# A change to a kernel

A Trainium2 kernel in Tile for eight cores. Each change is traced through the code before it is run; then its result is given, and at the end why.

## The inputs

From the reference program:

~~~python
D_MODEL = 1024
BATCH = 1
SEQ = 512
DEPTH = 1
ATTN_HEADS = 8
HEAD_DIM = 64
ATTN_WIDTH = ATTN_HEADS * HEAD_DIM
IDX_HEADS = 8
IDX_DIM = 64
TOPK_MAX = 256
Q_BLOCK = 128
POOL_WINDOWS = (2, 4, 8, 16)
POOL_GROUPS = len(POOL_WINDOWS)
POOL_WIDTH = D_MODEL - ATTN_WIDTH
POOL_GROUP_DIM = POOL_WIDTH // POOL_GROUPS
REL_BUCKETS = 32
REL_MAX_DIST = 128
N_GROUPS = 4
EXPERTS_PER_GROUP = 8
N_EXPERTS = N_GROUPS * EXPERTS_PER_GROUP
TOP_K_INNER = 2
D_EXPERT = 256
LN_EPS = 1e-5
DEEPNORM_ALPHA = (2 * DEPTH) ** 0.25
DEEPNORM_BETA = (8 * DEPTH) ** -0.25
Q_OFF = 0
K_OFF = Q_OFF + ATTN_WIDTH
V_OFF = K_OFF + ATTN_WIDTH
IQ_OFF = V_OFF + ATTN_WIDTH
IK_OFF = IQ_OFF + IDX_HEADS * IDX_DIM
IW_OFF = IK_OFF + IDX_DIM
P_OFF = IW_OFF + IDX_HEADS
IN_WIDTH = P_OFF + POOL_WIDTH
kernel_name = 'hybrid_dsa_pool_hmoe_deepnorm'
_drawn_inputs = setup_float32
def setup_float32(seed: int = 0) -> dict:
    key = jax.random.key(0)
    ks = jax.random.split(key, 17)
    nrm = lambda k, shape, s: jax.random.normal(k, shape, jnp.float32) * s
    col_scale = jnp.ones((IN_WIDTH,), jnp.float32).at[V_OFF:IQ_OFF].set(DEEPNORM_BETA)
    return {
        'x': nrm(ks[0], (BATCH, SEQ, D_MODEL), 1.0),
        'w_in': nrm(ks[1], (DEPTH, D_MODEL, IN_WIDTH), D_MODEL ** -0.5) * col_scale,
        'w_pool': nrm(ks[2], (DEPTH, POOL_GROUPS, POOL_GROUP_DIM, POOL_GROUP_DIM), POOL_GROUP_DIM ** -0.5),
        'pool_scale': 1.0 + nrm(ks[3], (DEPTH, POOL_WIDTH), 0.05),
        'w_out': nrm(ks[4], (DEPTH, D_MODEL, D_MODEL), D_MODEL ** -0.5) * DEEPNORM_BETA,
        'rel_bias': nrm(ks[5], (REL_BUCKETS, ATTN_HEADS), 0.5),
        'ln1_g': 1.0 + nrm(ks[6], (DEPTH, D_MODEL), 0.05),
        'ln1_b': nrm(ks[7], (DEPTH, D_MODEL), 0.02),
        'w_r1': nrm(ks[8], (DEPTH, D_MODEL, N_GROUPS), D_MODEL ** -0.5),
        'b_r1': nrm(ks[9], (DEPTH, N_GROUPS), 0.01),
        'w_r2': nrm(ks[10], (DEPTH, D_MODEL, N_EXPERTS), D_MODEL ** -0.5),
        'b_r2': nrm(ks[11], (DEPTH, N_EXPERTS), 0.01),
        'w_gate': nrm(ks[12], (DEPTH, N_EXPERTS, D_MODEL, D_EXPERT), D_MODEL ** -0.5),
        'w_up': nrm(ks[13], (DEPTH, N_EXPERTS, D_MODEL, D_EXPERT), D_MODEL ** -0.5),
        'w_down': nrm(ks[14], (DEPTH, N_EXPERTS, D_EXPERT, D_MODEL), D_EXPERT ** -0.5) * DEEPNORM_BETA,
        'ln2_g': 1.0 + nrm(ks[15], (DEPTH, D_MODEL), 0.05),
        'ln2_b': nrm(ks[16], (DEPTH, D_MODEL), 0.02),
    }
def setup_float32(seed=0):
    import zlib
    import numpy as np
    out = dict(_drawn_inputs(seed))
    spreads = {}
    factors = {'pool_scale': 3.225, 'rel_bias': 2.778, 'b_r1': 29.891, 'b_r2': 8.0, 'ln2_b': 2.861}
    for name, (base, spread) in spreads.items():
        noise = np.random.default_rng([zlib.crc32(name.encode()), seed]).standard_normal(out[name].shape)
        drawn = base * np.exp(spread * noise) if base else spread * noise
        out[name] = __import__('jax').numpy.asarray(drawn.astype(out[name].dtype))
    for name, factor in factors.items():
        out[name] = (out[name] * factor).astype(out[name].dtype)
    return out
def setup_inputs():
    return {k: jnp.asarray(v).astype(jnp.bfloat16) for k, v in setup_float32(0).items()}
~~~

## The kernel

This version passes the check below.

~~~python
import math
from statistics import NormalDist
import ml_dtypes
import numpy as np
import concourse.bass as bass
from concourse import mybir
from concourse.libnrt import PhysicalAddress, get_dma_mask_from_physical, logical_to_physical_core_id
F = mybir.ActivationFunctionType
A = mybir.AluOpType
X = mybir.AxisListType.X
BF = mybir.dt.bfloat16
F32 = mybir.dt.float32
U32 = mybir.dt.uint32
I32 = mybir.dt.int32
ENG = mybir.EngineType
NEG = -1.0e30
LOW = -(2.0 ** 127)
ALPHA = 2.0 ** 0.25
EPS = 1e-5
GROUP = [list(range(8))]
CAP = 64
NIT = 4
def input_shard_spec():
    c = ("core_a", "core_b", "hbm")
    return {
        "x": (None, c, None),
        "w_gate": (None, c, None, None),
        "w_up": (None, c, None, None),
        "w_down": (None, c, None, None),
    }
def _rel_bucket(n):
    n = np.maximum(n, 0)
    nf = np.maximum(n, 1).astype(np.float32)
    large = 16 + (np.log(nf / np.float32(16)) / np.float32(math.log(8.0)) * np.float32(16)).astype(np.int32)
    large = np.minimum(large, 31)
    return np.where(n < 16, n, large)
def _consts():
    bf = ml_dtypes.bfloat16
    ident = np.eye(128, dtype=np.float32)
    jrev = np.zeros((128, 128), np.float32)
    dup = np.zeros((128, 128), np.float32)
    for a in range(2):
        for i in range(64):
            jrev[a * 64 + 63 - i, a * 64 + i] = 1.0
            dup[a * 64 + i, i] = dup[a * 64 + i, 64 + i] = 1.0
    strict = np.triu(np.ones((128, 128), np.float32), 1)
    strict -= 4096.0 * ident
    quad = np.tile(np.eye(32, dtype=np.float32), (4, 4)) / 1024.0
    sel = np.zeros((128, 2, 32), np.float32)
    for p in range(128):
        for h in range(2):
            sel[p, h, h * 16 + p % 16] = 1.0
    cbf = np.concatenate([jrev, strict, quad, sel.reshape(128, 64)], axis=1).astype(bf)
    m = np.arange(1024)
    dist = 511 - m
    oh = np.zeros((33, 1024), np.float32)
    b = _rel_bucket(dist)
    for i in range(1024):
        oh[b[i] if dist[i] >= 0 else 32, i] = 1.0
        if dist[i] >= 0:
            oh[31, i] -= 1.0
    band = np.zeros((8, 128, 3, 128), np.float32)
    row = np.zeros((8, 128, 27), np.float32)
    nd = NormalDist()
    for r in range(8):
        w = (2, 4, 8, 16)[r // 2]
        for o in range(128):
            for kind in range(3):
                cnt = min(o + 1, w) if kind == 0 else w
                for s in range(o - cnt + 1, o + 1):
                    if kind < 2 and s >= 0:
                        band[r, s, kind, o] += 1.0 / cnt
                    if kind == 2 and s < 0:
                        band[r, 128 + s, kind, o] += 1.0 / cnt
                if kind < 2:
                    band[r, o, kind, o] -= 1.0
        for i in range(128):
            q = 64 * r + i % 64
            row[r, i, 26] = q
            n = q + 1
            row[r, i, 10:26] = np.arange(16)
            if n <= 128:
                row[r, i, 0:4] = (0.0, 0.0, -1.0e29, n)
            else:
                row[r, i, 0:4] = (1.0, nd.inv_cdf(1.0 - 124.0 / n), 0.0, 128.0)
                z = nd.inv_cdf(1.0 - 124.0 / n)
                row[r, i, 4:4 + NIT] = 0.8 * 0.75 ** np.arange(NIT) / (n * nd.pdf(z))
    return (np.concatenate([ident, dup], axis=1).astype(bf), cbf, oh.astype(bf), band.reshape(8, 128, 384).astype(bf),
            row)
def kernel(tc, ins, outs):
    nc = tc.nc
    PE, V, S, G = nc.tensor, nc.vector, nc.scalar, nc.gpsimd
    id_np, cbf_np, oh_np, band_np, row_np = _consts()
    id_d = nc.inline_tensor(id_np, name="id_const")
    cbf_d = nc.inline_tensor(cbf_np, name="cbf_const")
    oh_d = nc.inline_tensor(oh_np, name="oh_const")
    band_d = nc.inline_tensor(band_np, name="band_const")
    row_d = nc.inline_tensor(row_np, name="row_const")
    tab_d = nc.dram_tensor("tab_scratch", [8, 1024], BF)
    win = ins["w_in"][0].rearrange("(k p) n -> p k n", p=128)
    wout = ins["w_out"][0].rearrange("(k p) n -> p k n", p=128)
    xs_in = ins["x"][0]
    out = outs[0][0]
    with tc.sbuf_pool(name="s", bufs=1) as sp, tc.psum_pool(name="p", bufs=1) as pp, tc.manual_schedule(
        engines={ENG.PE, ENG.Activation, ENG.DVE, ENG.SP}
    ):
        def sb(name, shape, dt=BF, tag=None):
            return sp.tile(shape, dt, name=name, tag=tag or name)
        def ps(shape, dt=F32, tag="b"):
            return pp.tile(shape, dt, name="bank", tag=tag, bufs={"b": 3, "L": 4, "w": 1}[tag])
        wz = sb("wz", [128, 512])
        V.memset(wz[:], 0.0)
        p_warm = ps([128, 512], tag="w")
        def warm(n, w=256):
            for _ in range(n * 512 // w):
                PE.matmul(p_warm[:, 0:w], lhsT=wz[:, 0:128], rhs=wz[:, 0:w], start=True, stop=True)
        def fill(n):
            for _ in range(n):
                PE.matmul(p_warm[:, 0:128], lhsT=wz[:, 0:128], rhs=wz[:, 0:128], start=True, stop=True)
        fill(21)
        xin = sb("xin", [64, 1024])
        idd = sb("idd", [128, 256])
        ident = idd[:, 0:128]
        dup = idd[:, 128:256]
        w_ik = sb("w_ik", [128, 8, 72])
        w_iq = sb("w_iq", [128, 8, 512])
        cbf = sb("cbf", [128, 448])
        cf = sb("cf", [128, 72], F32)
        ohc = sb("ohc", [33, 1024])
        rbx = sb("rbx", [33, 8])
        wk = sb("wk", [128, 8, 128])
        wq = sb("wq", [128, 8, 64])
        wvu = sb("wvu", [128, 8, 2, 64])
        caus = sb("caus", [128, 512])
        row = sb("row", [128, 27], F32)
        band = sb("band", [128, 3, 128])
        bias = sb("bias", [128, 4, 256])
        w_o = sb("w_o", [128, 8, 1024])
        xr = sb("xr", [128, 512])
        wpl = sb("wpl", [64, 8, 128])
        pscale = sb("pscale", [128, 4])
        psrow = sb("psrow", [1, 512])
        wr = sb("wr", [128, 2, 4, 40])
        wr1 = sb("wr1", [128, 2, 4, 4])
        wr2 = sb("wr2", [128, 2, 4, 32])
        br = sb("br", [1, 40])
        gb = sb("gb", [1, 2, 1024])
        gq = sb("gq", [128, 2, 256])
        wgu = sb("wgu", [128, 4, 2, 8, 256])
        wd = sb("wd", [128, 4, 2, 1024])
        loads = []
        def load(o, i, depth=3):
            d = nc.sync.dma_start(out=o, in_=i, allow_slow_non_contiguous=True)
            if len(loads) >= depth:
                tc.add_manual_dep(
                    d.ins, loads[-depth].ins.name,
                    mybir.DependencyInfo(mybir.DependencyClass.Sync, mybir.DependencyReason.DATA),
                    reason="bounded queue depth",
                )
            loads.append(d)
            return d
        def gated(d, gate):
            tc.add_manual_dep(
                d.ins, gate.ins.name,
                mybir.DependencyInfo(mybir.DependencyClass.Sync, mybir.DependencyReason.DATA),
                reason="exchange first",
            )
        V.memset(rbx[:], NEG)
        nc.sync.dma_start(out=xin[:], in_=xs_in[:, :])
        S.dma_start(out=idd[:], in_=id_d[:, :])
        load(w_ik[:], win[:, :, 2048:2120])
        load(w_iq[:, :, 0:256], win[:, :, 1536:1792])
        load(w_iq[:, 0:4, 256:512], win[:, 0:4, 1792:2048])
        load(w_iq[:, 4:8, 256:512], win[:, 4:8, 1792:2048])
        S.preload_act_table(F.Exp)
        S.dma_start(out=row[:], in_=row_d[bass.ds(S.partition_id(), 1), :, :].rearrange("o p f -> (o p) f"))
        pid = nc.sync.partition_id()
        jrev = cbf[:, 0:128]
        strict = cbf[:, 128:256]
        iota = cf[:, 0:64]
        thr = cf[:, 64:72]
        ones = sb("ones", [128, 128])
        onesf = sb("onesf", [1, 128], F32)
        pairm = sb("pairm", [128, 128], F32)
        quadm = sb("quadm", [128, 128], F32)
        kpos = sb("kpos", [128, 512], F32, tag="ind")
        G.memset(ones[:], 1.0)
        G.memset(onesf[:], 1.0)
        onec = sb("onec", [128, 1], F32)
        V.memset(onec[:], 1.0)
        halfc = sb("halfc", [128, 1], F32)
        V.memset(halfc[:], 0.5)
        nhalf = sb("nhalf", [128, 1], F32)
        V.memset(nhalf[:], -0.5)
        qblk = sb("qblk", [128, 4, 128])
        iqblk = sb("iqblk", [128, 4, 128])
        G.tensor_copy(xr[0:64, :], xin[:, 0:512])
        G.tensor_copy(xr[64:128, :], xin[:, 512:1024])
        G.memset(iqblk[:], 0.0)
        G.tensor_scalar(pairm[:], dup, 1.0 / 1024.0, None, op0=A.mult)
        G.memset(qblk[:], 0.0)
        G.iota(kpos[:], [[1, 512]], base=0, channel_multiplier=0, allow_small_or_imprecise_dtypes=True)
        epsr = sb("epsr", [1, 2], F32)
        V.memset(epsr[:], 0.0)
        V.memset(epsr[:, 1:2], EPS)
        top2 = sb("top2", [64, 8], F32)
        top1 = sb("top1", [64, 8], F32)
        V.memset(top2[:], 3.0e38)
        V.memset(top1[:], 3.0e38)
        V.memset(br[:], NEG)
        V.memset(wr[:], 0.0)
        xd = sb("xd", [128, 8, 2, 64])
        p_x = ps([128, 8, 64], BF)
        for k in range(8):
            PE.transpose(p_x[:, k, :], xin[:, k * 128:(k + 1) * 128], ident[0:64, 0:64])
        V.tensor_copy(xd[:, :, 0, :], p_x[:])
        xd_done = S.activation(xd[:, :, 1, :], p_x[:], F.Copy)
        S.dma_start(out=ohc[:], in_=oh_d[:, :])
        S.dma_start(out=rbx[0:32, :], in_=ins["rel_bias"][:, :])
        fill(8)
        ikT = sb("ikT", [128, 64])
        xA = sb("xA", [128, 8, 512])
        ikA = sb("ikA", [128, 512])
        ks = sb("ks", [128, 256])
        kA = sb("kA", [128, 8, 256])
        qs = sb("qs", [64, 512])
        qA = sb("qA", [64, 8, 64])
        vs = sb("vs", [128, 4, 64])
        us = sb("us", [128, 4, 64])
        vA = sb("vA", [128, 8, 256])
        pls = sb("pls", [64, 512])
        plA = sb("plA", [64, 8, 64])
        with tc.collective(
            replica_groups=GROUP, shared_outs=[ikA[:], xA[:], kA[:], qA[:], vA[:], plA[:]], sems=6
        ) as cc:
            s_ik, s_x, s_k, s_q, s_v, s_pl = cc.sems
            p_ik = ps([128, 64])
            for a in range(2):
                for k in range(8):
                    PE.matmul(p_ik[a * 64:a * 64 + 64, :], lhsT=w_ik[:, k, 0:64], rhs=xd[:, k, 0, :], start=(k == 0), stop=(k == 7))
            ik_done = V.tensor_copy(ikT[:], p_ik[:])
            pr2 = (pid // 2) * 128
            load(wk[:], win[:, :, bass.ds(pr2 + 512, 128)])
            load(wq[:], win[:, :, bass.ds(pid * 64, 64)])
            load(wvu[:, :, 0, :], win[:, :, bass.ds(pid * 64 + 1024, 64)])
            load(wvu[:, :, 1, :], win[:, :, bass.ds(pid * 64 + 2120, 64)])
            i1 = cc.remote_dma_broadcast_einops(ikA[:].rearrange("p (r f) -> p r f", r=8), ikT[:], remote_sem=s_ik, repeat="R p f -> S p R f")
            i2 = cc.remote_dma_broadcast_einops(
                xA[:].rearrange("p k (r f) -> p k r f", r=8), xd[:, :, 0, :], remote_sem=s_x, repeat="R p k f -> S p k R f")
            G.tensor_scalar(caus[:], kpos[:], row[:, 26:27], NEG, op0=A.is_gt, op1=A.mult)
            fill(8)
            def iq_mm(h, p_iq, k0, k1):
                for k in range(k0, k1):
                    for j in (2 * h, 2 * h + 1):
                        PE.matmul(p_iq[:, j - 2 * h, :], lhsT=w_iq[:, k, j * 128:(j + 1) * 128], rhs=xd[:, k, 0, :], start=(k == 0 and j == 2 * h), stop=(k == 7), skip_group_check=True)
            def iq_copy(h, p_iq):
                jj = slice(2 * h, 2 * h + 2)
                V.tensor_copy(iqblk[0:64, jj, 0:64], p_iq[0:64])
                return V.tensor_copy(iqblk[64:128, jj, 64:128], p_iq[64:128])
            p_iq = [ps([128, 2, 64], tag="L") for _ in range(2)]
            iq_mm(0, p_iq[0], 0, 8)
            iq_done = iq_copy(0, p_iq[0])
            p_iw = ps([128, 8])
            for k in range(8):
                PE.matmul(p_iw[:], lhsT=xd[:, k, :, :].rearrange("p a f -> p (a f)"), rhs=w_ik[:, k, 64:72], start=(k == 0), stop=(k == 7))
            iw = sb("iw", [128, 4], F32)
            for a in range(2):
                pr = slice(a * 64, a * 64 + 64)
                V.tensor_copy(iw[pr, :], p_iw[pr, :].rearrange("p (j a) -> p a j", a=2)[:, a, :])
            wdiag = sb("wdiag", [128, 4, 128])
            V.tensor_tensor(wdiag[:], dup.unsqueeze(1).to_broadcast([128, 4, 128]), iw[:].unsqueeze(2).to_broadcast([128, 4, 128]), op=A.mult)
            iq_mm(1, p_iq[1], 0, 4)
            fill(4)
            cc.wait_inc(s_ik, i1, acquire=[ikA[:]])
            relu = sb("relu", [128, 4, 512])
            def dots(j):
                p_d = ps([128, 512], tag="L")
                PE.matmul(p_d[:], lhsT=iqblk[:, j, :], rhs=ikA[:], start=True, stop=True)
                return p_d
            p_d = [dots(0), dots(1)]
            iq_mm(1, p_iq[1], 4, 8)
            S.activation(relu[:, 0, :], p_d[0][:], F.Relu)
            iq_copy(1, p_iq[1])
            V.tensor_scalar(relu[:, 1, :], p_d[1][:], 0.0, None, op0=A.max)
            tab = sb("tab", [8, 1024])
            p_t = [ps([8, 512]) for _ in range(2)]
            for hf in range(2):
                PE.matmul(p_t[hf][:], lhsT=rbx[:], rhs=ohc[:, hf * 512:(hf + 1) * 512], start=True, stop=True)
            p_d += [dots(2), dots(3)]
            S.activation(relu[:, 2, :], p_d[2][:], F.Relu)
            V.tensor_scalar(relu[:, 3, :], p_d[3][:], 0.0, None, op0=A.max)
            for hf in range(2):
                S.activation(tab[:, hf * 512:(hf + 1) * 512], p_t[hf][:], F.Copy)
            S.dma_start(out=tab_d[:, :], in_=tab[:])
            p_s = ps([128, 512])
            for j in range(4):
                PE.matmul(p_s[:], lhsT=wdiag[:, j, :], rhs=relu[:, j, :], start=(j == 0), stop=False, skip_group_check=True)
            pidP = PE.partition_id()
            st6 = sb("st6", [128, 6], F32)
            mv = sb("mv", [128, 2], F32)
            sig = sb("sig", [128, 1], F32)
            t = sb("t", [128, 1], F32)
            dn = sb("dn", [128, NIT], F32)
            V.bn_stats(st6[:], p_s[:])
            V.bn_aggr(mv[:], st6[:])
            G.tensor_tensor(sig[:], mv[:, 1:2], halfc[:], op=A.pow)
            V.scalar_tensor_tensor(t[:], mv[:, 0:1], row[:, 0:1], row[:, 2:3], op0=A.mult, op1=A.add)
            cc.wait_inc(s_x, i2, acquire=[xA[:]])
            tok4 = (pidP % 2) * 256
            win0 = (pidP // 4 + (pidP + 2) // 8) * 128
            PE.matmul(p_s[:], lhsT=ident, rhs=caus[:], start=False, stop=True, skip_group_check=True)
            xb = sb("xb", [128, 512])
            S.activation(xb[:], p_s[:], F.Copy)
            p_k = ps([128, 256], tag="L")
            for k in range(8):
                PE.matmul(p_k[:], lhsT=wk[:, k, :], rhs=xA[:, k, bass.ds(tok4, 256)], start=(k == 0), stop=(k == 7))
            S.activation(ks[:], p_k[:], F.Copy)
            i3 = cc.remote_dma_broadcast_einops(kA[:], ks[:], remote_sem=s_k, repeat="R p f -> S p R f")
            off = 448 - pid * 64 + (pid // 4 + (pid + 2) // 8) * 128
            def toep(head0, nh, step):
                base = tab_d[head0:head0 + 1, bass.ds(off, 256)]
                return bass.AP(tensor=base.tensor, offset=base.offset, ap=[[1, 64], [step * 1024, nh], [1, 256]])
            wo_k = [4, 5, 6, 7, 0, 1, 2, 3]
            def wo_load(n, depth=3):
                for _ in range(n):
                    k = wo_k.pop(0)
                    load(w_o[:, k, :], wout[:, k, :], depth)
            nc.sync.dma_start(out=band[:].rearrange("p a b -> p (a b)"), in_=band_d[bass.ds(pid, 1), :, :].rearrange("o p f -> (o p) f"))
            nc.sync.dma_start(out=cbf[:], in_=cbf_d[:, :])
            for a in range(2):
                load(bias[a * 64:(a + 1) * 64, :, :], toep(a, 4, 2))
            wo_load(1)
            nc.sync.dma_start(out=wpl[:], in_=ins["w_pool"][0].rearrange("g (a c) d -> c (g a) d", a=2))
            nc.sync.dma_start(out=psrow[:], in_=ins["pool_scale"][:, :])
            wo_load(1)
            p_q = ps([64, 512], tag="L")
            for k in range(8):
                PE.matmul(p_q[:], lhsT=wq[:, k, :], rhs=xA[:, k, :], start=(k == 0), stop=(k == 7))
            S.activation(qs[:], p_q[:], F.Copy, scale=0.125)
            i3q = cc.remote_dma_broadcast_einops(qA[:], qs[:], remote_sem=s_q, rearrange="R p (S f) -> S p R f")
            p_vu = ps([128, 4, 128])
            for tt in range(4):
                for k in range(8):
                    PE.matmul(p_vu[:, tt, :], lhsT=xA[:, k, tt * 128:(tt + 1) * 128], rhs=wvu[:, k, :, :].rearrange("p a f -> p (a f)"), start=(k == 0), stop=(k == 7))
            vs_done = S.activation(vs[:], p_vu[:, :, 0:64], F.Copy)
            S.activation(us[:], p_vu[:, :, 64:128], F.Copy)
            warm(3)
            i4 = cc.remote_dma_broadcast_einops(vA[:], vs[:].rearrange("p t f -> p (t f)"), remote_sem=s_v, repeat="R p f -> S p R f")
            def gated_wo(n, gate):
                n0 = len(loads)
                wo_load(n)
                gated(loads[n0], gate)
            junk = sb("junk", [128, 512])
            cnt = sb("cnt", [128, NIT + 1], F32)
            tm = sb("tm", [128, 1], F32)
            V.scalar_tensor_tensor(t[:], sig[:], row[:, 1:2], t[:], op0=A.mult, op1=A.add)
            V.tensor_scalar(dn[:], row[:, 4:4 + NIT], sig[:], None, op0=A.mult)
            for n in range(NIT):
                c = cnt[:, n:n + 1]
                V.tensor_scalar(junk[:], xb[:], t[:], 0.0, op0=A.is_ge, op1=A.add, accum_out=c)
                V.scalar_tensor_tensor(tm[:], dn[:, n:n + 1], -121.0, t[:], op0=A.mult, op1=A.add)
                V.scalar_tensor_tensor(t[:], c, dn[:, n:n + 1], tm[:], op0=A.mult, op1=A.add)
            ind = sb("ind", [128, 512], F32)
            m = sb("m", [128, 1], F32)
            c = cnt[:, NIT:NIT + 1]
            y = sb("y", [128, 512], F32)
            pen = sb("pen", [128, 16], F32)
            v8 = sb("v8", [128, 16], F32)
            v8b = sb("v8b", [128, 16], F32)
            mb = sb("mb", [128, 512])
            bad = sb("bad", [128, 2], F32)
            V.tensor_scalar(ind[:], p_s[:], t[:], 0.0, op0=A.is_ge, op1=A.add, accum_out=c)
            V.scalar_tensor_tensor(y[:], ind[:], LOW, p_s[:], op0=A.mult, op1=A.add)
            V.tensor_tensor(m[:], row[:, 3:4], c, op=A.subtract)
            V.max(v8[:, 0:8], y[:])
            V.tensor_scalar(pen[:], row[:, 10:26], m[:], LOW, op0=A.is_ge, op1=A.mult)
            V.tensor_scalar(bad[:, 0:1], m[:], 16.5, None, op0=A.is_gt)
            V.scalar_tensor_tensor(v8b[:, 0:8], v8[:, 0:8], LOW / 2, pen[:, 0:8], op0=A.max, op1=A.add)
            V.scalar_tensor_tensor(bad[:, 1:2], m[:], -0.5, bad[:, 0:1], op0=A.is_lt, op1=A.add)
            p_fl = ps([1, 1])
            PE.matmul(p_fl[:], lhsT=bad[:, 1:2], rhs=onec[:], start=True, stop=True)
            fl = sb("fl", [1, 1], I32)
            S.activation(fl[:], p_fl[:], F.Copy)
            p_pl = ps([64, 4, 128])
            for o in range(4):
                PE.matmul(p_pl[:, o, :], lhsT=us[:, o, :], rhs=band[:, 0 if o == 0 else 1, :], start=True, stop=(o == 0))
                if o:
                    PE.matmul(p_pl[:, o, :], lhsT=us[:, o - 1, :], rhs=band[:, 2, :], start=False, stop=True)
            cc.wait_inc(s_q, i3q, acquire=[qA[:]])
            for a in range(2):
                pr = slice(a * 64, a * 64 + 64)
                S.activation(qblk[pr, :, a * 64:a * 64 + 64], qA[:].rearrange("p (j a) f -> p a j f", a=2)[:, a], F.Copy)
            V.match_replace(ind[:], v8b[:, 0:8], y[:], LOW)
            V.max(v8[:, 8:16], ind[:])
            V.scalar_tensor_tensor(v8b[:, 8:16], v8[:, 8:16], LOW / 2, pen[:, 8:16], op0=A.max, op1=A.add)
            V.match_replace(y[:], v8b[:, 8:16], ind[:], LOW)
            fv = nc.values_load(fl[0:1, 0:1], engines=(ENG.DVE,), min_val=0, max_val=128)
            V.tensor_scalar(mb[:], y[:], -1.0e38, NEG, op0=A.is_gt, op1=A.mult)
            p_sc = ps([128, 4])
            for g in range(4):
                PE.matmul(p_sc[:, g:g + 1], lhsT=psrow[0:1, g * 128:(g + 1) * 128], rhs=ones[0:1, 0:1], start=True, stop=True)
            pls_done = S.activation(pls[:], p_pl[:].rearrange("p a b -> p (a b)"), F.Copy)
            i5 = cc.remote_dma_broadcast_einops(plA[:], pls[:], remote_sem=s_pl, rearrange="R p (S f) -> S p R f")
            G.iota(cf[:, 0:64], [[1, CAP]], base=-4096, channel_multiplier=0, allow_small_or_imprecise_dtypes=True)
            G.iota(cf[:, 64:72], [[CAP, 8]], base=CAP, channel_multiplier=0, allow_small_or_imprecise_dtypes=True)
            S.activation(pscale[:], p_sc[:], F.Copy)
            oA = sb("oA", [128, 2, 8, 256])
            gated(G.memset(oA[:], 0.0), pls_done)
            def small(o, i):
                nc.sync.dma_start(out=o, in_=i, allow_slow_non_contiguous=True)
            def spread(j, n):
                base = ins[n][0:1, :]
                small(gq[:, j, :], bass.AP(tensor=base.tensor, offset=base.offset, ap=[[256, 4], [0, 32], [1, 256]]))
            wo_load(1)
            gated_wo(1, pls_done)
            small(br[:, 0:4], ins["b_r1"][:, :])
            small(br[:, 8:40], ins["b_r2"][:, :])
            wo_load(3, 4)
            small(gb[:, 0, :], ins["ln1_g"][:, :])
            wo_load(1, 4)
            small(gb[:, 1, :], ins["ln1_b"][:, :])
            moe_loads = []
            for e in range(4):
                for m, n in ((0, "w_gate"), (1, "w_up")):
                    src = ins[n][0][e].rearrange("(k p) n -> p k n", p=128)
                    for h in range(2):
                        moe_loads.append((wgu[:, e, m, 4 * h:4 * h + 4], src[:, 4 * h:4 * h + 4]))
            for h in range(2):
                for e in range(4):
                    src = ins["w_down"][0][e].rearrange("(k p) n -> p k n", p=128)
                    moe_loads.append((wd[:, e, :, h * 512:(h + 1) * 512], src[:, :, h * 512:(h + 1) * 512]))
            def moe_load(n, gate=None):
                for _ in range(n):
                    d = load(*moe_loads.pop(0), depth=4)
                    if gate is not None:
                        gated(d, gate)
            moe_load(1)
            small(wr1[:], ins["w_r1"][0].rearrange("(h p k) n -> p h k n", h=2, k=4))
            moe_load(1)
            small(wr2[:], ins["w_r2"][0].rearrange("(h p k) n -> p h k n", h=2, k=4))
            moe_load(1)
            moe_load(1)
            moe_load(4)
            moe_load(1)
            p_l = [ps([128, 512], tag="L") for _ in range(4)]
            warm(4)
            cc.wait_inc(s_k, i3, acquire=[kA[:]])
            for j in range(4):
                PE.matmul(p_l[j][:], lhsT=qblk[:, j, :], rhs=kA[:, 2 * j:2 * j + 2, :].rearrange("p t f -> p (t f)"), start=True, stop=False, skip_group_check=True)
                PE.matmul(p_l[j][:, bass.ds(win0, 256)], lhsT=jrev, rhs=bias[:, j, :], start=False, stop=True, skip_group_check=True)
            cc.wait_inc(s_v, i4, acquire=[vA[:]])
            cc.wait_inc(s_pl, i5, acquire=[plA[:]])
        catT = sb("catT", [128, 8, 64])
        with tc.If(fv > 0):
            m8 = sb("m8", [128, 8], F32)
            V.tensor_copy(y[:], p_s[:])
            with tc.tile_critical(name="topk"):
                with V.Fori(0, 16):
                    V.max(m8[:], y[:])
                    V.match_replace(y[:], m8[:], y[:], LOW)
            V.tensor_scalar(ind[:], p_s[:], -1.0e29, NEG, op0=A.is_lt, op1=A.mult)
            V.tensor_scalar(y[:], y[:], -1.0e38, NEG, op0=A.is_gt, op1=A.mult)
            V.tensor_tensor(mb[:], y[:], ind[:], op=A.add)
        lg = sb("lg", [128, 4, 512], F32)
        P = sb("P", [128, 4, 512])
        nmax = sb("nmax", [128, 4], F32)
        den = sb("den", [128, 4], F32)
        rden = sb("rden", [128, 4], F32)
        dg = sb("dg", [128, 4, 128])
        PT = sb("PT", [128, 4, 4, 128])
        def soft1(j):
            V.tensor_tensor_reduce(lg[:, j, :], p_l[j][:], mb[:], -1.0, 3.0e38, A.add, A.min, nmax[:, j:j + 1])
            S.activation(P[:, j, :], lg[:, j, :], F.Exp, scale=-1.0, bias=nmax[:, j:j + 1], accum_out=den[:, j:j + 1])
        def soft2(*js):
            for j in js:
                V.reciprocal(rden[:, j:j + 1], den[:, j:j + 1])
            for j in js:
                V.tensor_scalar(dg[:, j, :], ident, rden[:, j:j + 1], None, op0=A.mult)
        def trans(j):
            p_t = ps([128, 4, 128], tag="L")
            for tt in range(4):
                PE.matmul(p_t[:, tt, :], lhsT=P[:, j, tt * 128:(tt + 1) * 128], rhs=dg[:, j, :], start=True, stop=True)
            return p_t
        def evac(j, p_t, dve):
            if dve:
                V.tensor_copy(PT[:, j], p_t[:])
            else:
                S.activation(PT[:, j], p_t[:], F.Copy)
        def pv(j, tag="b"):
            p_av = ps([128, 64], tag=tag)
            for a in range(2):
                h = 2 * j + a
                for tt in range(4):
                    PE.matmul(p_av[a * 64:a * 64 + 64, :], lhsT=vA[:, h, tt * 64:(tt + 1) * 64], rhs=PT[:, j, tt, a * 64:a * 64 + 64], start=(tt == 0), stop=(tt == 3), skip_group_check=True)
            return p_av
        def cat(j, p_av, dve):
            if dve:
                V.tensor_copy(catT[:, j, :], p_av[:])
            else:
                S.activation(catT[:, j, :], p_av[:], F.Copy)
        def oproj(j):
            for hf in range(2):
                PE.matmul(p_o[hf * 64:hf * 64 + 64, :], lhsT=catT[:, j, :], rhs=w_o[:, j, hf * 512:(hf + 1) * 512], start=False, stop=(j == 3), skip_group_check=True)
        for j in range(3):
            soft1(j)
        p_m = ps([128, 4, 64])
        for g in range(4):
            for a in range(2):
                PE.matmul(p_m[:, g, :], lhsT=wpl[:, 2 * g + a, :], rhs=plA[:, 2 * g + a, :], start=(a == 0), stop=(a == 1))
        V.reciprocal(rden[:, 0:1], den[:, 0:1])
        V.tensor_tensor(catT[:, 4:8, :], p_m[:], pscale[:].unsqueeze(2).to_broadcast([128, 4, 64]), op=A.mult)
        V.tensor_scalar(dg[:, 0, :], ident, rden[:, 0:1], None, op0=A.mult)
        soft1(3)
        p_o = ps([128, 512])
        def pool_o(k, first=False):
            for hf in range(2):
                PE.matmul(p_o[hf * 64:hf * 64 + 64, :], lhsT=catT[:, k, :], rhs=w_o[:, k, hf * 512:(hf + 1) * 512], start=first, stop=False, skip_group_check=True)
        fill(14)
        pool_o(4, True)
        soft2(1, 2)
        pool_o(5)
        pool_o(6)
        pool_o(7)
        t0 = trans(0)
        t1 = trans(1)
        t2 = trans(2)
        evac(0, t0, False)
        soft2(3)
        evac(1, t1, True)
        t3 = trans(3)
        evac(2, t2, False)
        evac(3, t3, True)
        a0 = pv(0)
        cat(0, a0, False)
        a1 = pv(1)
        cat(1, a1, False)
        a2 = pv(2, "L")
        cat(2, a2, False)
        S.preload_act_table(F.Sqrt)
        oproj(0)
        oproj(1)
        a3 = pv(3, "L")
        cat(3, a3, True)
        p_gb = [ps([128, 512], tag="L") for _ in range(2)]
        def spread_gb(j):
            for hf in range(2):
                PE.matmul(p_gb[j][hf * 64:hf * 64 + 64, :], lhsT=ones[0:1, 0:64], rhs=gb[0:1, j, hf * 512:(hf + 1) * 512], start=True, stop=True, skip_group_check=True)
        oproj(2)
        oproj(3)
        spread_gb(0)
        G.tensor_copy(wr[:, :, :, 0:4], wr1[:])
        G.tensor_copy(wr[:, :, :, 8:40], wr2[:])
        def ln_a(res, parts, w, mat, nm, wn=0):
            yy = sb("yy" + nm, [128, w], F32)
            sq = sb("sq" + nm, [128, w])
            n = len(parts)
            st = sb("st" + nm, [128, 2 * n], F32)
            p_st = ps([128, 2])
            warm(wn)
            PE.matmul(p_st[:], lhsT=onesf[:], rhs=epsr[:], start=True, stop=False)
            for h, p_y in enumerate(parts):
                hs = slice(h * w // n, (h + 1) * w // n)
                V.scalar_tensor_tensor(yy[:, hs], res[:, hs], ALPHA, p_y, op0=A.mult, op1=A.add, accum_out=st[:, 2 * h:2 * h + 1])
                if h == 1:
                    V.scalar_tensor_tensor(sq[:, hs], yy[:, hs], 1.0, yy[:, hs], op0=A.mult, op1=A.mult, accum_out=st[:, 2 * h + 1:2 * h + 2])
                else:
                    S.activation(sq[:, hs], yy[:, hs], F.Square, accum_out=st[:, 2 * h + 1:2 * h + 2])
                PE.matmul(p_st[:], lhsT=mat, rhs=st[:, 2 * h:2 * h + 2], start=False, stop=(h == n - 1))
            return yy, p_st
        def ln_b(yy, p_st, w, g, nm):
            nv = sb("nv" + nm, [128, 1], F32)
            sd = sb("sd" + nm, [128, 1], F32)
            u1 = sb("u1" + nm, [128, w], F32)
            V.tensor_scalar(nv[:], p_st[:, 0:1], p_st[:, 0:1], p_st[:, 1:2], op0=A.mult, op1=A.subtract)
            S.activation(sd[:], nv[:], F.Sqrt, scale=-1.0)
            V.scalar_tensor_tensor(u1[:], yy[:], p_st[:, 0:1], g, op0=A.subtract, op1=A.mult)
            return sd, u1
        def ln_c(sd, u1, b, o):
            V.reciprocal(sd[:], sd[:])
            return V.scalar_tensor_tensor(o, u1[:], sd[:], b, op0=A.mult, op1=A.add)
        hb = sb("hb", [128, 512])
        yy, p_st = ln_a(xr[:], [p_o[:, 0:256], p_o[:, 256:512]], 512, pairm[:], "1", 3)
        spread_gb(1)
        warm(5)
        rs, u1 = ln_b(yy, p_st, 512, p_gb[0][:], "1")
        S.preload_act_table(F.Exp)
        hb_done = ln_c(rs, u1, p_gb[1][:], hb[:])
        hA = sb("hA", [128, 4, 1024], tag="w_iq")
        cA = sb("cA", [128, 4, 4])
        recv = sb("recv", [128, 2, 2, 1024], tag="xA")
        yp = sb("yp", [128, 4, 1024], tag="w_o")
        with tc.collective(replica_groups=GROUP, shared_outs=[hA[:], cA[:], recv[:], oA[:]], sems=9) as cc:
            s_h0, s_h1, s_c = cc.sems[0:3]
            s_y, s_o = cc.sems[3:7], cc.sems[7:9]
            j0 = cc.remote_dma_broadcast_einops(hA[:, :, 0:512], hb[0:64, :], remote_sem=s_h0, repeat="R (t i) f -> S (R i) t f", sizes=dict(t=4, i=16))
            j1 = cc.remote_dma_broadcast_einops(hA[:, :, 512:1024], hb[64:128, :], remote_sem=s_h1, repeat="R (t i) f -> S (R i) t f", sizes=dict(t=4, i=16))
            hT = sb("hT", [128, 2, 4, 64])
            p_h = ps([128, 4, 128], BF)
            for k in range(4):
                PE.transpose(p_h[:, k, :], hb[:].rearrange("p (j k) -> p k j", k=4)[:, k, :], ident)
            hT_done = V.tensor_copy(hT[:].rearrange("p h c t -> p c h t"), p_h[:].rearrange("p c (h t) -> p c h t", h=2))
            moe_load(1, hT_done)
            p_r = ps([64, 40])
            PE.matmul(p_r[:], lhsT=ones[0:1, 0:64], rhs=br[:], start=True, stop=False)
            for k in range(8):
                PE.matmul(p_r[:], lhsT=hT[:, k // 4, k % 4, :], rhs=wr[:, k // 4, k % 4, :], start=False, stop=(k == 7))
            hbq = sb("hbq", [128, 2, 256])
            warm(4)
            p_hq = ps([128, 2, 256])
            for half in range(2):
                for cq in range(4):
                    h0 = (cq // 2) * 64 + half * 32
                    PE.matmul(p_hq[cq * 32:cq * 32 + 32, half, :], lhsT=ident[:, h0:h0 + 32], rhs=hb[:, (cq % 2) * 256:(cq % 2) * 256 + 256], start=(half == 0), stop=True, skip_group_check=True, tile_position=(0, cq * 32))
            warm(6)
            V.tensor_reduce(top1[:, 0:1], p_r[:, 0:4], axis=X, op=A.max)
            gmr = sb("gmr", [64, 8], F32)
            V.match_replace(gmr[:], top1[:], p_r[:, 0:8], LOW)
            ngm = sb("ngm", [64, 1], F32)
            V.tensor_scalar(ngm[:], top1[:, 0:1], -1.0, None, op0=A.mult)
            gpen = sb("gpen", [64, 4], F32)
            V.tensor_scalar(gpen[:], gmr[:, 0:4], LOW / 2, NEG, op0=A.is_gt, op1=A.mult)
            lsel = sb("lsel", [64, 32], F32)
            V.tensor_tensor(lsel[:].rearrange("p (g e) -> p g e", g=4), p_r[:, 8:40].rearrange("p (g e) -> p g e", g=4), gpen[:].unsqueeze(2).to_broadcast([64, 4, 8]), op=A.add)
            eg = sb("eg", [64, 4], F32)
            seg = sb("seg", [64, 1], F32)
            S.activation(eg[:], p_r[:, 0:4], F.Exp, bias=ngm[:], accum_out=seg[:])
            em = sb("em", [64, 8], F32)
            V.max(em[:], lsel[:])
            nem = sb("nem", [64, 1], F32)
            V.tensor_scalar(nem[:], em[:, 0:1], -1.0, None, op0=A.mult)
            V.tensor_copy(top2[:, 0:2], em[:, 0:2])
            rseg = sb("rseg", [64, 1], F32)
            V.reciprocal(rseg[:], seg[:])
            sw = sb("sw", [64, 1], F32)
            e2 = sb("e2", [64, 2], F32)
            S.activation(e2[:], em[:, 0:2], F.Exp, bias=nem[:], accum_out=sw[:])
            E = sb("E", [64, 32], F32)
            S.activation(E[:], lsel[:], F.Exp, bias=nem[:])
            S.preload_act_table(F.Silu)
            S.activation(hbq[:], p_hq[:], F.Copy)
            S.activation(quadm[:], cbf[:, 256:384], F.Copy)
            mrk = sb("mrk", [64, 32], F32)
            V.match_replace(mrk[:], top2[:], lsel[:], LOW)
            cw = sb("cw", [64, 32], F32)
            rw = sb("rw", [64, 1], F32)
            V.reciprocal(rw[:], sw[:])
            cw_done = V.tensor_scalar(cw[:], mrk[:], LOW / 2, rw[:], op0=A.is_lt, op1=A.mult)
            cmb = sb("cmb", [64, 32])
            V.scalar_tensor_tensor(cmb[:], cw[:], rseg[:], E[:], op0=A.mult, op1=A.mult)
            moe_load(len(moe_loads), cw_done)
            spread(0, "ln2_g")
            spread(1, "ln2_b")
            j2 = cc.remote_dma_broadcast_einops(cA[:], cmb[:], remote_sem=s_c, rearrange="R (t i) (S e) -> S (R i) t e", sizes=dict(t=4, i=16, e=4))
            cc.wait_inc(s_h0, j0, acquire=[hA[:, :, 0:512]])
            cc.wait_inc(s_h1, j1, acquire=[hA[:, :, 512:1024]])
            cc.wait_inc(s_c, j2, acquire=[cA[:]])
            msk = sb("msk", [128, 4, 4])
            V.tensor_scalar(msk[:], cA[:], 0.0, None, op0=A.is_gt)
            p_ca = ps([128, 2, 4])
            p_cb = ps([128, 3, 4])
            p_c = [p_ca[:, 0, :], p_ca[:, 1, :], p_cb[:, 0, :], p_cb[:, 1, :], p_cb[:, 2, :]]
            for tt in range(4):
                for tp in range(tt + 1):
                    PE.matmul(p_c[tt], lhsT=strict if tp == tt else ones, rhs=msk[:, tp, :], start=(tp == 0), stop=(tp == tt))
            for tp in range(4):
                PE.matmul(p_c[4], lhsT=ones, rhs=msk[:, tp, :], start=(tp == 0), stop=(tp == 3))
            posf = sb("posf", [128, 4, 4], F32)
            mx = sb("mx", [1, 1], F32)
            nj = sb("nj", [1, 8], F32)
            nxf = sb("nxf", [1, 1], F32)
            nxi = sb("nxi", [1, 1], I32)
            D = sb("D", [128, 4, 4, CAP])
            xg = sb("xg", [128, 8, 4 * CAP])
            wsl = sb("wsl", [128, 2], F32)
            DT = sb("DT", [128, 2, 4, 128])
            ys = sb("ys", [128, 2, 1024])
            sg = [sb("sg%d" % e, [128, 2, CAP], F32) for e in range(4)]
            aT = [sb("aT%d" % e, [128, 2, CAP]) for e in range(4)]
            yx = sb("yx", [128, 4, 1024], tag="lg")
            small_ops = [
                lambda: None,
                lambda: V.tensor_reduce(mx[:], p_cb[0:1, 2, :], axis=X, op=A.max),
                lambda: V.tensor_scalar(nj[:], thr[0:1, :], mx[:], 0.0, op0=A.is_lt, op1=A.add, accum_out=nxf[:]),
                lambda: V.tensor_scalar(nxi[:], nxf[:], 4.0, None, op0=A.mult),
            ]
            for tt in range(4):
                V.tensor_tensor(D[:, tt], iota.unsqueeze(1).to_broadcast([128, 4, CAP]), p_c[tt].unsqueeze(2).to_broadcast([128, 4, CAP]), op=A.is_equal)
                small_ops[tt]()
            V.tensor_copy(posf[:, 0:2], p_ca[:])
            V.tensor_copy(posf[:, 2:4], p_cb[:, 0:2])
            def gather(kks, acts):
                p_gs = [ps([128, 2, 4 * CAP], tag="L") for _ in kks]
                for tt in range(4):
                    for kk, p_g in zip(kks, p_gs):
                        for b in range(2):
                            k = kk * 2 + b
                            PE.matmul(p_g[:, b, :], lhsT=hA[:, tt, k * 128:(k + 1) * 128], rhs=D[:, tt].rearrange("p e c -> p (e c)"), start=(tt == 0 and b == 0), stop=(tt == 3), skip_group_check=True)
                for kk, p_g, act in zip(kks, p_gs, acts):
                    if act:
                        S.activation(xg[:, kk * 2:kk * 2 + 2, :], p_g[:], F.Copy)
                    else:
                        V.tensor_copy(xg[:, kk * 2:kk * 2 + 2, :], p_g[:])
            gather((0, 1), (True, True))
            nx = nc.values_load(nxi[0:1, 0:1], engines=(ENG.PE, ENG.Activation, ENG.DVE, ENG.Pool, ENG.SP), min_val=0, max_val=32)
            D2 = sb("D2", [128, 4, CAP])
            Dw = sb("Dw", [128, 4, CAP])
            xr2 = sb("xr2", [CAP, 1024], tag="plA")
            xg2 = sb("xg2", [128, 8, CAP], tag="kA")
            DT2 = sb("DT2", [CAP, 4, 128], tag="P")
            ys2 = sb("ys2", [CAP, 1024], tag="relu")
            sg2 = sb("sg2", [CAP, 256], F32)
            ar2 = sb("ar2", [CAP, 256])
            aT2 = sb("aT2", [128, 2, CAP])
            def gate_up(e):
                p_f = ps([128, 2, 2, CAP], tag="L")
                for mm in range(2):
                    for f in range(2):
                        for k in range(8):
                            PE.matmul(p_f[:, mm, f, :], lhsT=wgu[:, e, mm, k, f * 128:(f + 1) * 128], rhs=xg[:, k, e * CAP:(e + 1) * CAP], start=(k == 0), stop=(k == 7))
                S.activation(sg[e][:], p_f[:, 0], F.Silu)
                V.tensor_tensor(aT[e][:], sg[e][:], p_f[:, 1], op=A.mult)
            def down():
                for hf in range(2):
                    for pr in range(2):
                        p_y = ps([128, 512])
                        for a in range(2):
                            e = pr * 2 + a
                            for f in range(2):
                                PE.matmul(p_y[a * 64:a * 64 + 64, :], lhsT=aT[e][:, f, :], rhs=wd[:, e, f, hf * 512:(hf + 1) * 512], start=(f == 0), stop=(f == 1), skip_group_check=True)
                        if pr:
                            V.tensor_scalar(ys[:, pr, hf * 512:(hf + 1) * 512], p_y[:], wsl[:, pr:pr + 1], None, op0=A.mult)
                        else:
                            S.activation(ys[:, pr, hf * 512:(hf + 1) * 512], p_y[:], F.Copy, scale=wsl[:, pr:pr + 1])
            def combine(tts, hf):
                p_ys = [ps([128, 512], tag="L") for _ in tts]
                order = [(pr, a) for pr in range(2) for a in range(2)]
                if tts[0] or hf:
                    order = [(pr, a) for a in range(2) for pr in range(2)]
                for pr, a in order:
                        tt, p_y = tts[a], p_ys[a]
                        PE.matmul(p_y[:], lhsT=DT[:, pr, tt, :], rhs=ys[:, pr, hf * 512:(hf + 1) * 512], start=(pr == 0), stop=(pr == 1))
                for tt, p_y in zip(tts, p_ys):
                    o = yp[:, tt, hf * 512:(hf + 1) * 512]
                    if tt % 2:
                        V.tensor_copy(o, p_y[:])
                    else:
                        S.activation(o, p_y[:], F.Copy)
            gather((2, 3), (False, True))
            p_w = ps([128, 2, 4])
            for pr in range(2):
                for tt in range(4):
                    PE.matmul(p_w[:, pr, :], lhsT=D[:, tt, 2 * pr:2 * pr + 2, :].rearrange("p e c -> p (e c)"), rhs=cA[:, tt, :], start=(tt == 0), stop=(tt == 3))
            for pr in range(2):
                for a in range(2):
                    S.activation(wsl[a * 64:a * 64 + 64, pr:pr + 1], p_w[a * 64:a * 64 + 64, pr, 2 * pr + a:2 * pr + a + 1], F.Copy)
            for pr in range(2):
                p_t = ps([128, 4, 128], BF)
                for tt in range(4):
                    PE.transpose(p_t[:, tt, :], D[:, tt, 2 * pr:2 * pr + 2, :].rearrange("p e c -> p (e c)"), ident)
                V.tensor_copy(DT[:, pr], p_t[:])
            nxv = nc.values_load(nxi[0:1, 0:1], engines=(ENG.DVE,), min_val=0, max_val=32)
            for e in range(4):
                gate_up(e)
            down()
            with tc.If(nx > 0):
                V.memset(yx[:], 0.0)
                with tc.For_i(0, nx) as i:
                    e = i % 4
                    pe = posf[:, :, bass.ds(e, 1)]
                    V.tensor_scalar(pe, pe, -float(CAP), None, op0=A.add)
                    V.tensor_tensor(D2[:], iota.unsqueeze(1).to_broadcast([128, 4, CAP]), pe.to_broadcast([128, 4, CAP]), op=A.is_equal)
                    V.tensor_tensor(Dw[:], D2[:], cA[:, :, bass.ds(e, 1)].to_broadcast([128, 4, CAP]), op=A.mult)
                    for hf in range(2):
                        p_g = ps([CAP, 512])
                        for tt in range(4):
                            PE.matmul(p_g[:], lhsT=D2[:, tt, :], rhs=hA[:, tt, hf * 512:(hf + 1) * 512], start=(tt == 0), stop=(tt == 3))
                        V.tensor_copy(xr2[:, hf * 512:(hf + 1) * 512], p_g[:])
                    p_t = ps([128, 8, CAP], BF)
                    for k in range(8):
                        PE.transpose(p_t[:, k, :], xr2[:, k * 128:(k + 1) * 128], ident[0:CAP, 0:CAP])
                    V.tensor_copy(xg2[:], p_t[:])
                    p_f = ps([CAP, 2, 256])
                    for mm in range(2):
                        for k in range(8):
                            PE.matmul(p_f[:, mm, :], lhsT=xg2[:, k, :], rhs=wgu[:, bass.ds(e, 1), mm, k, :].rearrange("p o f -> p (o f)"), start=(k == 0), stop=(k == 7))
                    S.activation(sg2[:], p_f[:, 0, :], F.Silu)
                    V.tensor_tensor(ar2[:], sg2[:], p_f[:, 1, :], op=A.mult)
                    p_t = ps([128, 2, CAP], BF)
                    for f in range(2):
                        PE.transpose(p_t[:, f, :], ar2[:, f * 128:(f + 1) * 128], ident[0:CAP, 0:CAP])
                    V.tensor_copy(aT2[:], p_t[:])
                    p_t = ps([CAP, 4, 128], BF)
                    for tt in range(4):
                        PE.transpose(p_t[:, tt, :], Dw[:, tt, :], ident)
                    V.tensor_copy(DT2[:], p_t[:])
                    for hf in range(2):
                        hs = slice(hf * 512, (hf + 1) * 512)
                        p_y = ps([CAP, 512])
                        for f in range(2):
                            PE.matmul(p_y[:], lhsT=aT2[:, f, :], rhs=wd[:, bass.ds(e, 1), f, hs].rearrange("p o f -> p (o f)"), start=(f == 0), stop=(f == 1))
                        V.tensor_copy(ys2[:, hs], p_y[:])
                        for tt in range(4):
                            p_y = ps([128, 512])
                            PE.matmul(p_y[:], lhsT=DT2[:, tt, :], rhs=ys2[:, hs], start=True, stop=True)
                            V.tensor_tensor(yx[:, tt, hs], p_y[:], yx[:, tt, hs], op=A.add)
            for half in range(2):
                tp = slice(2 * half, 2 * half + 2)
                for hf in range(2):
                    hs = slice(hf * 512, (hf + 1) * 512)
                    combine((2 * half, 2 * half + 1), hf)
                    with tc.If(nxv > 0):
                        V.tensor_tensor(yp[:, tp, hs], yp[:, tp, hs], yx[:, tp, hs], op=A.add)
                    jy = cc.remote_dma_broadcast_einops(
                        recv[:, half, :, hs], yp[:, tp, hs], remote_sem=s_y[2 * half + hf],
                        rearrange="R (S i) t f -> S (R i) t f", sizes=dict(i=16))
                    cc.wait_inc(s_y[2 * half + hf], jy, acquire=[recv[:, half, :, hs]])
            ob = sb("ob", [128, 2, 256])
            S.preload_act_table(F.Sqrt)
            def z_sum(half):
                p_z = ps([128, 256])
                for cq in range(4):
                    for t in range(2):
                        PE.matmul(p_z[cq * 32:cq * 32 + 32, :], lhsT=cbf[:, 384 + t * 32:416 + t * 32], rhs=recv[:, half, t, cq * 256:cq * 256 + 256], start=(t == 0), stop=(t == 1), skip_group_check=True, tile_position=(0, cq * 32))
                return p_z
            args = []
            for half in range(2):
                p_z = z_sum(half)
                args.append(ln_a(hbq[:, half], [p_z[:]], 256, quadm[:], "2%d" % half))
                if half == 0:
                    args[0] = ln_b(*args[0], 256, gq[:, 0, :], "20")
            ln_c(*args[0], gq[:, 1, :], ob[:, 0])
            args[1] = ln_b(*args[1], 256, gq[:, 0, :], "21")
            ln_c(*args[1], gq[:, 1, :], ob[:, 1])
            for arm in tc.SwitchCoreId([ENG.Pool], n=128):
                me = arm.logical
                first = me - me % 8
                phys = [logical_to_physical_core_id(first + r, arm.node_id_4, trn_type="TRN2") for r in range(8)]
                masks = [get_dma_mask_from_physical(q, phys[0]) for q in phys]
                to = PhysicalAddress.from_phys(phys[0], node_id=arm.node_id_4)
                for half in range(2):
                    cc.remote_dma(oA[:, half, me % 8], ob[:, half], remote_sem=s_o[half], pid=to.pnc, routing_id=to.rid, dma_engine_mask=masks[me % 8])
                if me % 8 == 0:
                    for half in range(2):
                        cc.wait_inc(s_o[half], sum(bin(q).count("1") for q in masks), acquire=[oA[:, half]])
        ov = out.rearrange("(r h t) (c f) -> h c t r f", r=8, h=2, c=4)
        for half in range(2):
            for cq in range(4):
                (nc.sync if cq % 2 else S).dma_start(out=ov[half, cq], in_=oA[cq * 32:cq * 32 + 32, half])
~~~

## The check

Each version is built for the chip and then run in the instruction-level simulator with its race detector on. The run must end, and the outputs must be finite and agree with the reference within bounds. A version can fail by a data race, a semaphore race, a deadlock, NaN or inf, wrong values, a read of memory that it has not written, or a refusal by the build. The simulator fills memory that was never written with NaN and refuses most reads of bytes that still belong to an earlier tile. Tile gives a tile its slot at its first write; tiles of one tag take their slots in the order in which the code first writes them, while other ready work may be reordered; a deadlock over slots is found when the kernel is built. The race detector takes semaphore waits and drains, with what follows from them, as order. Queue order serves between TensorE's matmuls and transposes, except in the row-tile case below; on another engine it does not order a compute instruction's write after an earlier compute instruction's read, whatever the distance. It also counts as data races, when nothing orders them, two engines on one PSUM bank and 32-partition quadrant, reads included; two matmuls from different row tiles of one tiling mode into one bank and quadrant; and two Pool instructions in which different Q7 cores both read or both write the same 16 partitions, the cores being counted from each operand's start partition. A wait on an engine's compute instruction covers its earlier compute instructions. Most reads of SBUF or PSUM bytes last written under another tensor's name are refused, padding included.

## Change 1, to the kernel above

~~~diff
--- before.py
+++ after.py
@@ -374,7 +374,7 @@
             V.tensor_tensor(m[:], row[:, 3:4], c, op=A.subtract)
             V.max(v8[:, 0:8], y[:])
             V.tensor_scalar(pen[:], row[:, 10:26], m[:], LOW, op0=A.is_ge, op1=A.mult)
-            V.tensor_scalar(bad[:, 0:1], m[:], 16.5, None, op0=A.is_gt)
+            V.tensor_scalar(bad[:, 0:1], m[:], -1000.5, None, op0=A.is_gt)
             V.scalar_tensor_tensor(v8b[:, 0:8], v8[:, 0:8], LOW / 2, pen[:, 0:8], op0=A.max, op1=A.add)
             V.scalar_tensor_tensor(bad[:, 1:2], m[:], -0.5, bad[:, 0:1], op0=A.is_lt, op1=A.add)
             p_fl = ps([1, 1])
~~~

### Trace

1. There is one hunk. In `V.tensor_scalar(bad[:, 0:1], m[:], 16.5, None, op0=A.is_gt)` the immediate becomes -1000.5. It touches `bad` column 0 (f32, 128 partitions), and through it `bad[:, 1:2]`, `p_fl`, `fl`, the register `fv` and the branch `tc.If(fv > 0)`. No shape, tag, bank or static semaphore changes.

2. Legality: VectorE takes an fp32 immediate, and -1000.5 is exact in fp32. Operands and engine are unchanged, and the build sees the same instruction list.

3. What does the compare give? `m` is `row[:, 3:4]` minus `c`. For a row with n <= 128, column 3 is n, and the threshold -1.0e29 counts the n causal entries, so m is 0. For longer rows column 3 is 128 and c is between 0 and 512, so m lies in -384..128. Every m exceeds -1000.5, so `bad[:, 0:1]` is 1.0 on all 128 partitions.

4. `V.scalar_tensor_tensor(bad[:, 1:2], m[:], -0.5, bad[:, 0:1], op0=A.is_lt, op1=A.add)` then gives 1, or 2 where c exceeds 128. The matmul with `onec` sums 128 partitions, so `fl` is 128 plus the number of rows with m < -0.5.

5. Is 128 within `values_load(fl[0:1, 0:1], engines=(ENG.DVE,), min_val=0, max_val=128)`? With no row below -0.5 it equals the limit. One such row puts it above the limit. Before, the two conditions excluded each other, so 128 was a true bound. The loop aims at about 121 entries (`-121.0`), which makes m about 7; whether any row overshoots depends on the data. This stays a lesser risk.

6. In either case fv > 0, so each core runs the block that used to be skipped when no row was bad. Its values: `V.tensor_copy(y[:], p_s[:])` refills y. `V.Fori(0, 16)` takes eight maxima a trip: trip 0 marks entries 1-8 with LOW, trip 8 marks 65-72, trip 15 marks 121-128. LOW is -1.7e38, below -1.0e38, so marked entries get 0 and others NEG. `ind` puts NEG on causal-masked entries, which matters for n < 128. `mb` is the sum, at most two NEGs, about -2e30, finite in bf16. In serial order this is the exact top 128, so values are not the fault.

7. Are the buffers live? `p_s` is read in the branch in the printed code, so its "b" slot is accounted for until then. `y`, `ind` and `mb` have earlier writers under the same names; `m8` is written by the first `V.max` before it is read. No unwritten bytes are read.

8. Order inside the loop. The two instructions are `V.max(m8[:], y[:])` and `V.match_replace(y[:], m8[:], y[:], LOW)`, under `tc.tile_critical(name="topk")`, the construct for custom synchronization. Between them no wait, increment or drain is printed. Trip 0: max reads y and writes m8; match_replace reads m8 at once and overwrites y. Trip 1: max reads y just written and overwrites the m8 that match_replace just read. Trips 8 and 15 repeat the same pairs.

9. Does the VectorE queue close this? The Trainium skill's VectorE page states that DRAIN after each op is not a data-visibility fence: an immediately following same-engine read can be stale without a semaphore. The check adds that queue order outside TensorE does not order a write after an earlier read, whatever the distance. Both max-read-y then match_replace-write-y, and match_replace-read-m8 then max-write-m8, are such pairs.

10. Could the scheduler put waits there? Outside the critical section it generates the semaphores; inside, the ordering belongs to the author, and the loop repeats a body without printed semaphore values. Whether the engine loop itself drains at its back edge is not printed; it would not order the two instructions within one trip.

11. After the loop, `V.tensor_scalar(y[:], y[:], ...)` and the adding into `mb` are outside the critical section and get generated waits. The softmax reads `mb` afterwards, with ordinary dependencies. Other engines are only delayed.

12. Weighing: the values would be right in serial order, and the range limit is met unless a row overshoots. The first expected failure is the newly executed pair on `m8` and `y`, unordered by any printed line, from trip 0 on every core. Forecast: a data race in the forced fallback; a pass remains possible if the loop construct supplies order that is not visible.

Verdict before the run: it fails with a data race (chance of passing: 42 in 100).

### Result

The version failed with a data race.

~~~text
concourse.bass_interp.WorkerRaceCondition: Worker process crashed during simulation: 1 (exit code 1), 2 (exit code 1), 3 (exit code 1), 4 (exit code 1), 5 (exit code 1), 6 (exit code 1), 7 (exit code 1), 8 (exit code 1)
Worker 1 raised bass_rust.RaceCondition: Single-core race (core 0)
READ(m8_558) without proper synchronization with prior op WRITE(m8_558) which is DVE instruction #54, but this READ is only synchronized with DVE instructions through #53.
Prior Instruction I-567 : DVE Max out=[dt.float32@m8_558_set:[[8, 128], [1, 8]]] in=[dt.float32@y_456_set:[[512, 128], [1, 512]]]  layer=timed_kernel
Current Instruction I-568 : DVE MatchReplace out=[dt.float32@y_456_set:[[512, 128], [1, 512]]] in=[dt.float32@m8_558_set:[[8, 128], [1, 8]], dt.float32@y_456_set:[[512, 128], [1, 512]]] imm_value=-1.7014118346046923e+38  layer=timed_kernel
Prior Instruction Traceback:
File "kernel.py", line 459, in kernel
V.max(m8[:], y[:])
Current Instruction Traceback:
File "kernel.py", line 460, in kernel
V.match_replace(y[:], m8[:], y[:], LOW)
(The other workers' errors are in this exception's `raised`
~~~

## Trying a fix

Step 8 found this: I-567, `V.max`, is DVE #54 and writes m8_558, while I-568, `V.match_replace`, is synchronized only through #53. The immediate -1000.5 exposes it. A repair must order all 16 trips; unrolling outside `tc.tile_critical` gives Tile every dependence, including trip to trip.

~~~diff
--- before.py
+++ after.py
@@ -455,8 +455,7 @@
             m8 = sb("m8", [128, 8], F32)
             V.tensor_copy(y[:], p_s[:])
-            with tc.tile_critical(name="topk"):
-                with V.Fori(0, 16):
-                    V.max(m8[:], y[:])
-                    V.match_replace(y[:], m8[:], y[:], LOW)
+            for _ in range(16):
+                V.max(m8[:], y[:])
+                V.match_replace(y[:], m8[:], y[:], LOW)
             V.tensor_scalar(ind[:], p_s[:], -1.0e29, NEG, op0=A.is_lt, op1=A.mult)
             V.tensor_scalar(y[:], y[:], -1.0e38, NEG, op0=A.is_gt, op1=A.mult)
~~~

Tile sees all 32 instructions and generates waits for each write and reuse of `m8` and `y`, so the race closes. The arithmetic still marks 16 * 8 = 128 entries. No tile or bank is added; the branch only holds more instructions. The `max_val=128` limit holds when no row has m below -0.5, as the passing kernel, which seemingly never entered this racy block, suggests. A fault hidden later in the forced branch is the remaining risk. Chance of passing: 88 in 100.

The patched version passed the check.

The pass confirms that unrolled, traced accesses to `m8` and `y` close the reported race, with the forced branch kept; the patched version was not run on a chip. The patch cures the fault and gives up the engine loop and the critical section as one unit. The pass does not prove `max_val=128` a sound bound: with the change, `fl` exceeds it if any row has m < -0.5, so that limit is another place to mend.

## Why change 1 failed

The deciding rule is from the Trainium skill's VectorE page: the DRAIN after an op does not make a same-engine read-after-write safe. Inside `tile_critical` the semaphores are the author's to write.

Before the change the branch protected these lines: a bad row needed `m` above 16.5 or below -0.5, so the block was likely not entered in the passing run.

On a chip, that page measured stale reads between consecutive DVE ops without a semaphore, of a `[P,1]` scalar operand and of a tile's tail; this exact pair is not run there, but harm is likely.

The trace in hindsight. Steps 8 and 9 decided it. Step 9 states the read-after-write rule, but the pairs it goes on to name, "Both max-read-y then match_replace-write-y, and match_replace-read-m8 then max-write-m8", are write-after-read pairs; the reported one is a read after a write, which step 8 noted ("reads m8 at once").

The result bears out step 10: no order was supplied between the two instructions within a trip. Whether the engine loop drains at its back edge stays open. Step 5's doubt about a sum above 128 did not stop the patched version, which keeps `max_val=128`. The chance of a pass that step 12 left open rested on what the loop construct emits, which is not printed.

To carry over. When a change to a condition makes a rarely taken branch run, check its body as new code; inside `tile_critical`, look for a written wait or drain between a VectorE write and a later VectorE read or write of the same bytes, and between a read and a later write of them, from trip to trip too.
